# Hybrid block: forgetting attention, SSD and gated LRU, with output projection

A Trainium2 kernel in Tile, and a series of changes to it. Each change is traced through the code, then its result is given.

The kernel normalises `x`, transposes it into high and low float32r halves in `uh` and `ul`, and projects it by column groups with three matmuls per K tile, storing the results in DRAM tiles. While `g1` is open it also computes `dt`, `acs`, the forget-gate sums and other per-token constants, using a `softplus` built from `Tanh` and a series. The second phase interleaves eight attention heads, written as a generator, with 32 calls of `ssd_unit`, one per chunk of 128 tokens and group, carrying the state in `state[g]`. The last phase scales the SSD outputs, transposes them and the attention outputs, multiplies these and the LRU outputs by `w_out` and adds `x`. Tile supplies the semaphores from the tile accesses, and pools with one to six slots per tag bound how far the engines run ahead.

## The inputs

The reference program's inputs, by name, type and shape:

~~~text
x: float32 [1, 2048, 1024]
norm_g: float32 [1, 1024]
w_in: float32 [1, 1024, 5656]
q_norm_g: float32 [1, 64]
k_norm_g: float32 [1, 64]
forget_b: float32 [1, 8]
ssd_conv_w: float32 [1, 4, 1536]
ssd_conv_b: float32 [1, 1536]
ssd_dt_bias: float32 [1, 16]
ssd_a_log: float32 [1, 16]
ssd_d: float32 [1, 16]
ssd_norm_g: float32 [1, 1024]
lru_conv_w: float32 [1, 4, 512]
lru_conv_b: float32 [1, 512]
lru_w_a: float32 [1, 8, 64, 64]
lru_b_a: float32 [1, 512]
lru_w_x: float32 [1, 8, 64, 64]
lru_b_x: float32 [1, 512]
lru_lambda: float32 [1, 512]
w_out: float32 [1, 2048, 1024]
~~~

## The kernel

This version passes the check below.

~~~python
from contextlib import ExitStack
import concourse.bass as bass
import concourse.tile as tile
from concourse import mybir
from concourse.masks import make_identity
from concourse._compat import with_exitstack
F32 = mybir.dt.float32
F32R = mybir.dt.float32r
I32 = mybir.dt.int32
AF = mybir.ActivationFunctionType
ALU = mybir.AluOpType
AX = mybir.AxisListType
PSUM = bass.MemoryType.PSUM
DRAM = bass.MemoryType.DRAM
P = 128
S = 2048
D = 1024
NT = S // P
KD = D // P
EPS = 1e-6
C_Q, C_K, C_V, C_ZA, C_F, C_ZS, C_X, C_DT, C_XL, C_ZL = (
    0, 512, 1024, 1536, 2048, 2056, 3080, 4616, 4632, 5144)
NEG = -1.0e30
@with_exitstack
def hybrid_block(ctx, tc, x, norm_g, w_in, q_norm_g, k_norm_g, forget_b, ssd_conv_w, ssd_conv_b,
                 ssd_dt_bias, ssd_a_log, ssd_d, ssd_norm_g, lru_conv_w, lru_conv_b, lru_w_a,
                 lru_b_a, lru_w_x, lru_b_x, lru_lambda, w_out, out):
    nc = tc.nc
    V, A, G, T = nc.vector, nc.scalar, nc.gpsimd, nc.tensor
    dma = nc.sync.dma_start
    w_in = w_in[0]
    w_out = w_out[0]
    xf = x[0]
    of = out[0]
    cp = ctx.enter_context(tc.tile_pool(name="const", bufs=1))
    dp = ctx.enter_context(tc.tile_pool(name="dram", bufs=1, space=DRAM))
    def dram(name, shape, dt=F32):
        return dp.tile(shape, dt, name=name, tag=name)
    qk_d = {(w, u, p): dram(f"{w}{u}_d{p}", [P, S])
            for w in "qk" for u in "hl" for p in range(4)}
    v_d = [dram(f"v_d{p}", [S, 2, P]) for p in range(4)]
    za_d = [dram(f"za_d{p}", [S, P]) for p in range(4)]
    xs_d = [dram(f"xs_d{g}", [S, 512]) for g in range(2)]
    b_d = [dram(f"b_d{g}", [S, P]) for g in range(2)]
    bt_d = [dram(f"bt_d{g}", [P, S]) for g in range(2)]
    ct_d = [dram(f"ct_d{g}", [P, S]) for g in range(2)]
    zs_d = [dram(f"zs_d{g}", [S, 512]) for g in range(2)]
    acs_d = dram("acs_d", [NT, 16, P])
    c_d = dram("c_d", [8, NT, P])
    gy_d = dram("gy_d", [S, 1024])
    at_d = dram("at_d", [S, 512])
    lr_d = [dram(f"lr_d{m}", [P, S]) for m in range(4)]
    def ctile(name, shape, dt=F32):
        return cp.tile(shape, dt, name=name, tag=name)
    ident = ctile("ident", [P, P])
    make_identity(nc, ident)
    ones = ctile("ones", [P, P])
    V.memset(ones, 1.0)
    tri = ctile("tri", [P, P])
    G.affine_select(out=tri, in_=ones, pattern=[[1, P]], compare_op=ALU.is_ge, fill=0.0,
                    base=0, channel_multiplier=-1)
    cmask = ctile("cmask", [P, P])
    V.memset(cmask, 0.0)
    G.affine_select(out=cmask, in_=cmask, pattern=[[-1, P]], compare_op=ALU.is_ge, fill=-NEG,
                    base=0, channel_multiplier=1)
    fold = ctile("fold", [P, 64])
    V.tensor_copy(fold[0:64, :], ident[0:64, 0:64])
    V.tensor_copy(fold[64:128, :], ident[64:128, 64:128])
    dtb = ctile("dtb", [P, 16])
    alg = ctile("alg", [P, 16])
    fgb = ctile("fgb", [P, 8])
    drow = ctile("drow", [P, 16])
    nc.scalar.dma_start(dtb, ssd_dt_bias[0:1, :].partition_broadcast(P))
    nc.scalar.dma_start(alg, ssd_a_log[0:1, :].partition_broadcast(P))
    nc.scalar.dma_start(fgb, forget_b[0:1, :].partition_broadcast(P))
    nc.scalar.dma_start(drow, ssd_d[0:1, :].partition_broadcast(P))
    NV = 110
    cv = ctile("cv", [P, NV])
    CV = {}
    dt = ctile("dt", [P, NT, 16])
    adt = ctile("adt", [P, NT, 16])
    acs = ctile("acs", [P, NT, 16])
    eacs = ctile("eacs", [P, NT, 16])
    dec = ctile("dec", [P, NT, 16])
    etot = ctile("etot", [P, NT, 16])
    ssg = ctile("ssg", [P, NT, 2])
    lsp = ctile("lsp", [P, 4])
    nlsp = ctile("nlsp", [P, 4])
    def rsqrt(pool, y, v, n, tag):
        i1 = pool.tile([P, n], I32, name=f"{tag}_i", tag="rs_i")
        t = pool.tile([P, n], F32, name=f"{tag}_t", tag="rs_t")
        V.tensor_scalar(i1, v.bitcast(I32), 1, None, op0=ALU.logical_shift_right)
        V.tensor_scalar(y.bitcast(I32), i1, -1.0, float(0x5F3759DF), op0=ALU.mult, op1=ALU.add)
        for _ in range(4):
            V.tensor_tensor(t, y, y, op=ALU.mult)
            V.tensor_tensor(t, t, v, op=ALU.mult)
            V.tensor_scalar(t, t, -0.5, 1.5, op0=ALU.mult, op1=ALU.add)
            V.tensor_tensor(y, y, t, op=ALU.mult)
    def softplus(pool, y, xin, shape, tag):
        def tmp(nm):
            return pool.tile(shape, F32, name=f"{tag}_{nm}", tag=f"sp_{nm}_{shape[1]}")
        ax, e, d, z2, p = tmp("a"), tmp("e"), tmp("d"), tmp("z"), tmp("p")
        V.scalar_tensor_tensor(ax, xin, -1.0, xin, op0=ALU.mult, op1=ALU.max)
        A.activation(e, ax, AF.Tanh, scale=1.0 / 16.0)
        V.tensor_scalar(d, e, 1.0, None, op0=ALU.add)
        V.reciprocal(d, d)
        V.tensor_scalar(e, e, -1.0, 1.0, op0=ALU.mult, op1=ALU.add)
        V.tensor_tensor(e, e, d, op=ALU.mult)
        for _ in range(3):
            V.tensor_tensor(e, e, e, op=ALU.mult)
        V.tensor_scalar(d, e, 2.0, None, op0=ALU.add)
        V.reciprocal(d, d)
        V.tensor_tensor(e, e, d, op=ALU.mult)
        V.tensor_tensor(z2, e, e, op=ALU.mult)
        V.tensor_scalar(p, z2, 1.0 / 19.0, None, op0=ALU.mult)
        for k in (17, 15, 13, 11, 9, 7, 5, 3):
            V.scalar_tensor_tensor(p, p, 1.0 / k, z2, op0=ALU.add, op1=ALU.mult)
        V.scalar_tensor_tensor(p, p, 1.0, e, op0=ALU.add, op1=ALU.mult)
        V.tensor_scalar(ax, xin, 0.0, None, op0=ALU.max)
        V.scalar_tensor_tensor(y, p, 2.0, ax, op0=ALU.mult, op1=ALU.add)
    pb = ExitStack()
    up = pb.enter_context(tc.tile_pool(name="up", bufs=1))
    psj = pb.enter_context(tc.tile_pool(name="psj", bufs=4, space=PSUM))
    pst = pb.enter_context(tc.tile_pool(name="pst", bufs=2, space=PSUM))
    psm = pb.enter_context(tc.tile_pool(name="psm", bufs=2, space=PSUM))
    uh = [up.tile([P, S], F32R, name=f"uh{k}", tag=f"uh{k}") for k in range(KD)]
    ul = [up.tile([P, S], F32R, name=f"ul{k}", tag=f"ul{k}") for k in range(KD)]
    with tc.tile_pool(name="p0", bufs=2) as p0, tc.tile_pool(name="p01", bufs=1) as p01:
        rows = p01.tile([P, P], F32, name="rows")
        V.memset(rows, 0.0)
        r = 0
        def put(name, src, n):
            nonlocal r
            nc.scalar.dma_start(rows[r:r + n, :], src)
            CV[name] = r
            r += n
        put("ng", norm_g[0].rearrange("(k p) -> k p", p=P), 8)
        put("cw", ssd_conv_w[0].rearrange("t (k p) -> (t k) p", p=P), 48)
        put("cb", ssd_conv_b[0].rearrange("(k p) -> k p", p=P), 12)
        put("lw", lru_conv_w[0].rearrange("t (k p) -> (t k) p", p=P), 16)
        put("lb", lru_conv_b[0].rearrange("(k p) -> k p", p=P), 4)
        put("ba", lru_b_a[0].rearrange("(k p) -> k p", p=P), 4)
        put("bx", lru_b_x[0].rearrange("(k p) -> k p", p=P), 4)
        put("lam", lru_lambda[0].rearrange("(k p) -> k p", p=P), 4)
        put("sg", ssd_norm_g[0].rearrange("(k p) -> k p", p=P), 8)
        for nm, src in (("qg", q_norm_g), ("kg", k_norm_g)):
            nc.scalar.dma_start(rows[r:r + 1, 0:64], src[0:1, :])
            nc.scalar.dma_start(rows[r:r + 1, 64:128], src[0:1, :])
            CV[nm] = r
            r += 1
        assert r == NV
        pr = psm.tile([P, P], F32, name="pr", tag="pm")
        T.transpose(pr, rows, ident)
        V.tensor_copy(cv, pr[:, 0:NV])
        def c1(name, i=0):
            j = CV[name] + i
            return cv[:, j:j + 1]
        j = CV["cw"]
        V.tensor_scalar(cv[:, j:j + 60], cv[:, j:j + 60], 0.5, None, op0=ALU.mult)
        j = CV["qg"]
        V.tensor_scalar(cv[:, j:j + 1], cv[:, j:j + 1], 0.125, None, op0=ALU.mult)
        j = CV["ba"]
        V.tensor_scalar(cv[:, j:j + 4], cv[:, j:j + 4], -1.0, None, op0=ALU.mult)
        j = CV["bx"]
        V.tensor_scalar(cv[:, j:j + 4], cv[:, j:j + 4], 0.5, None, op0=ALU.mult)
        for tb in range(4):
            xt = p0.tile([P, 4, D], F32, name=f"xt{tb}", tag="xt")
            ss = p0.tile([P, 4], F32, name=f"ss{tb}", tag="ss")
            rs = p0.tile([P, 4], F32, name=f"rs{tb}", tag="rs")
            sq = p01.tile([P, D], F32, name=f"sq{tb}", tag="sq")
            for i in range(4):
                t = tb * 4 + i
                dma(xt[:, i, :], xf[t * P:(t + 1) * P, :])
                A.activation(sq, xt[:, i, :], AF.Square, accum_out=ss[:, i:i + 1])
            V.tensor_scalar(ss, ss, 1.0 / D, EPS, op0=ALU.mult, op1=ALU.add)
            rsqrt(p0, rs, ss, 4, f"r0{tb}")
            for i in range(4):
                V.tensor_scalar(xt[:, i, :], xt[:, i, :], rs[:, i:i + 1], None, op0=ALU.mult)
            for k in range(KD):
                pt = pst.tile([P, 512], F32, name=f"pu{tb}_{k}", tag="pt")
                for i in range(4):
                    T.transpose(pt[:, i * P:(i + 1) * P], xt[:, i, k * P:(k + 1) * P], ident)
                sl = slice(tb * 512, tb * 512 + 512)
                A.activation(uh[k][:, sl], pt, AF.Copy, scale=c1("ng", k))
                V.scalar_tensor_tensor(ul[k][:, sl], pt, c1("ng", k), uh[k][:, sl].bitcast(F32),
                                       op0=ALU.mult, op1=ALU.subtract)
    wp1 = pb.enter_context(tc.tile_pool(name="wp1", bufs=1))
    wp = pb.enter_context(tc.tile_pool(name="wp", bufs=2))
    gcount = [0]
    def weights(cols):
        n = sum(w for _, w in cols)
        i = gcount[0]
        gcount[0] += 1
        raw = wp1.tile([P, KD, n], F32, name=f"wr{i}", tag="wr")
        wh = wp.tile([P, KD, n], F32R, name=f"wh{i}", tag="wh")
        wl = wp.tile([P, KD, n], F32R, name=f"wl{i}", tag="wl")
        o = 0
        for c, w in cols:
            dma(raw[:, :, o:o + w], w_in[:, c:c + w].rearrange("(k p) c -> p k c", p=P))
            o += w
        for h in range(2):
            sl = slice(h * 4, h * 4 + 4)
            A.copy(wh[:, sl, :], raw[:, sl, :])
            V.tensor_tensor(wl[:, sl, :], raw[:, sl, :], wh[:, sl, :].bitcast(F32),
                            op=ALU.subtract)
        return wh, wl, n
    def proj_tok(w, t, name):
        wh, wl, n = w
        ps = psj.tile([P, 512], F32, name=name, tag="pj")
        sl = slice(t * P, t * P + P)
        for k in range(KD):
            T.matmul(ps[:, 0:n], uh[k][:, sl], wh[:, k, :], start=(k == 0), stop=False)
            T.matmul(ps[:, 0:n], uh[k][:, sl], wl[:, k, :], start=False, stop=False)
            T.matmul(ps[:, 0:n], ul[k][:, sl], wh[:, k, :], start=False, stop=(k == KD - 1))
        return ps
    def proj_ch(w, m, tb, name):
        wh, wl, n = w
        ps = psj.tile([P, 512], F32, name=name, tag="pj")
        sl = slice(tb * 512, tb * 512 + 512)
        ms = slice(m * P, m * P + P)
        for k in range(KD):
            T.matmul(ps, wh[:, k, ms], uh[k][:, sl], start=(k == 0), stop=False)
            T.matmul(ps, wh[:, k, ms], ul[k][:, sl], start=False, stop=False)
            T.matmul(ps, wl[:, k, ms], uh[k][:, sl], start=False, stop=(k == KD - 1))
        return ps
    def group_vz(pool, p, fd=None):
        cols = [(C_V + p * P, P), (C_ZA + p * P, P)]
        if p == 0:
            cols += [(C_F, 8), (C_DT, 16)]
        w = weights(cols)
        for t4 in range(4):
            vs = pool.tile([P, 4, 2, P], F32R, name=f"vs{p}_{t4}", tag="qk")
            zt = pool.tile([P, 4, P], F32, name=f"zt{p}_{t4}", tag="zt")
            for i in range(4):
                t = t4 * 4 + i
                ps = proj_tok(w, t, f"pvz{p}_{t}")
                pv = ps[:, 0:P].rearrange("p (h d) -> p h d", d=64)
                A.activation(vs[:, i, :, 0:64], pv, AF.Copy, scale=0.5)
                V.scalar_tensor_tensor(vs[:, i, :, 64:128], pv, 0.5,
                                       vs[:, i, :, 0:64].bitcast(F32), op0=ALU.mult,
                                       op1=ALU.subtract)
                th = pool.tile([P, P], F32, name=f"th{p}_{t}", tag="thz")
                A.activation(th, ps[:, P:2 * P], AF.Tanh, scale=0.5)
                V.scalar_tensor_tensor(zt[:, i, :], th, 1.0, ps[:, P:2 * P], op0=ALU.add,
                                       op1=ALU.mult)
                if p == 0:
                    V.tensor_copy(fd[:, t, :], ps[:, 256:280])
            rr = slice(t4 * 512, t4 * 512 + 512)
            dma(v_d[p][rr].rearrange("(i p) h c -> p i (h c)", p=P),
                vs.bitcast(F32).rearrange("p i h c -> p i (h c)"))
            dma(za_d[p][rr, :].rearrange("(i p) c -> p i c", p=P), zt)
    with tc.tile_pool(name="g0", bufs=2) as g0, tc.tile_pool(name="g01", bufs=1) as g01:
        fd = g01.tile([P, NT, 24], F32, name="fd")
        group_vz(g0, 0, fd)
        with tc.tile_pool(name="g1", bufs=1) as g1:
            xd = g1.tile([P, NT, 16], F32, name="xd")
            V.tensor_tensor(xd, fd[:, :, 8:24], dtb.unsqueeze(1).broadcast_to([P, NT, 16]),
                            op=ALU.add)
            softplus(g1, dt.rearrange("p a b -> p (a b)"), xd.rearrange("p a b -> p (a b)"),
                     [P, 256], "spd")
            A.activation(alg, alg, AF.Exp)
            V.tensor_scalar(alg, alg, -1.0, None, op0=ALU.mult)
            V.tensor_tensor(adt, dt, alg.unsqueeze(1).broadcast_to([P, NT, 16]), op=ALU.mult)
            adt2 = adt.rearrange("p a b -> p (a b)")
            acs2 = acs.rearrange("p a b -> p (a b)")
            pa = psm.tile([P, 512], F32, name="pacs", tag="pm")
            T.matmul(pa[:, 0:256], tri, adt2, start=True, stop=True)
            V.tensor_copy(acs2, pa[:, 0:256])
            pa = psm.tile([P, 512], F32, name="ptot", tag="pm")
            T.matmul(pa[:, 0:256], ones, adt2, start=True, stop=True)
            A.activation(eacs.rearrange("p a b -> p (a b)"), acs2, AF.Exp)
            A.activation(etot.rearrange("p a b -> p (a b)"), pa[:, 0:256], AF.Exp)
            V.tensor_tensor(dec.rearrange("p a b -> p (a b)"), pa[:, 0:256], acs2,
                            op=ALU.subtract)
            A.activation(dec, dec, AF.Exp)
            ar = g1.tile([P, 2, P], F32, name="ar")
            for h in range(2):
                pq = pst.tile([P, 512], F32, name=f"par{h}", tag="pt")
                T.transpose(pq[:, 0:P], acs2[:, h * P:(h + 1) * P], ident)
                V.tensor_copy(ar[:, h, :], pq[:, 0:P])
            dma(acs_d.rearrange("(h c) e l -> (c e) h l", h=2), ar)
            fx = g1.tile([P, NT, 8], F32, name="fx")
            V.tensor_tensor(fx, fd[:, :, 0:8], fgb.unsqueeze(1).broadcast_to([P, NT, 8]),
                            op=ALU.add)
            fx2 = fx.rearrange("p a b -> p (a b)")
            V.tensor_scalar(fx2, fx2, -1.0, None, op0=ALU.mult)
            lf = g1.tile([P, P], F32, name="lf")
            softplus(g1, lf, fx2, [P, P], "spf")
            V.tensor_scalar(lf, lf, -1.0, None, op0=ALU.mult)
            pc = psm.tile([P, 512], F32, name="pc", tag="pm")
            T.matmul(pc[:, 0:P], tri, lf, start=True, stop=True)
            cc = g1.tile([P, NT, 8], F32, name="cc")
            V.tensor_copy(cc.rearrange("p a b -> p (a b)"), pc[:, 0:P])
            pc = psm.tile([P, 512], F32, name="pc2", tag="pm")
            T.matmul(pc[:, 0:P], ones, lf, start=True, stop=True)
            tt = g1.tile([P, NT, 8], F32, name="tt")
            V.tensor_copy(tt.rearrange("p a b -> p (a b)"), pc[:, 0:P])
            for t in range(1, NT):
                V.tensor_tensor(cc[:, t, :], cc[:, t, :], tt[:, t - 1, :], op=ALU.add)
                if t < NT - 1:
                    V.tensor_tensor(tt[:, t, :], tt[:, t, :], tt[:, t - 1, :], op=ALU.add)
            pq = pst.tile([P, 512], F32, name="pct", tag="pt")
            T.transpose(pq[:, 0:P], cc.rearrange("p a b -> p (a b)"), ident)
            cr = g1.tile([P, P], F32, name="cr")
            V.tensor_copy(cr, pq[:, 0:P])
            for t in range(NT):
                nc.scalar.dma_start(c_d[:, t, :], cr[t * 8:(t + 1) * 8, :])
            ll = g1.tile([P, 4], F32, name="ll")
            j = CV["lam"]
            V.tensor_scalar(ll, cv[:, j:j + 4], -1.0, None, op0=ALU.mult)
            softplus(g1, lsp, ll, [P, 4], "spl")
            V.tensor_scalar(lsp, lsp, 8.0, None, op0=ALU.mult)
            V.tensor_scalar(nlsp, lsp, -1.0, None, op0=ALU.mult)
    def conv(pool, ps, prev, wname, bname, m, nm, ntile, acc):
        rt = pool.tile([P, 515], F32, name=f"rt{nm}", tag="rt")
        A.copy(rt[:, 3:515], ps)
        if prev is None:
            G.memset(rt[:, 0:3], 0.0)
        else:
            G.tensor_copy(rt[:, 0:3], prev[:, 512:515])
        A.activation(acc, ps, AF.Identity, scale=c1(wname, 3 * ntile + m), bias=c1(bname, m))
        for k in range(3):
            V.scalar_tensor_tensor(acc, rt[:, k:k + 512], c1(wname, k * ntile + m), acc,
                                   op0=ALU.mult, op1=ALU.add)
        return rt
    with tc.tile_pool(name="cvp", bufs=2) as pool:
        for gq in range(6):
            w = weights([(C_X + gq * 256, 256)])
            for mm in range(2):
                m = gq * 2 + mm
                prev = None
                for tb in range(4):
                    nm = f"x{m}_{tb}"
                    ps = proj_ch(w, mm, tb, f"px{nm}")
                    acc = pool.tile([P, 512], F32, name=f"acc{nm}", tag="acc")
                    prev = conv(pool, ps, prev, "cw", "cb", m, nm, 12, acc)
                    th = pool.tile([P, 512], F32, name=f"thx{nm}", tag="thx")
                    A.activation(th, acc, AF.Tanh)
                    V.scalar_tensor_tensor(acc, th, 1.0, acc, op0=ALU.add, op1=ALU.mult)
                    ts = slice(tb * 512, tb * 512 + 512)
                    if m >= 8:
                        dma((bt_d if m < 10 else ct_d)[m % 2][:, ts], acc)
                    if m < 10:
                        pt = pst.tile([P, 4, P], F32, name=f"ptx{nm}", tag="pt")
                        for i in range(4):
                            T.transpose(pt[:, i, :], acc[:, i * P:(i + 1) * P], ident)
                        st = pool.tile([P, 4, P], F32, name=f"st{nm}", tag="stx")
                        A.copy(st, pt)
                        if m < 8:
                            dst = xs_d[m // 4][ts, (m % 4) * P:(m % 4 + 1) * P]
                        else:
                            dst = b_d[m - 8][ts, :]
                        dma(dst.rearrange("(i p) c -> p i c", p=P), st)
    with tc.tile_pool(name="lp1", bufs=1) as lp1, tc.tile_pool(name="lp", bufs=2) as pool:
        wbd = {}
        HB = 1024
        for mp in range(2):
            wx = weights([(C_XL + mp * 256, 256)])
            wz = weights([(C_ZL + mp * 256, 256)])
            for mm in range(2):
                m = mp * 2 + mm
                prev = None
                hcol = None
                for nm, src in (("a", lru_w_a), ("x", lru_w_x)):
                    wt = pool.tile([P, P], F32, name=f"bd{nm}{m}", tag=f"bd{nm}")
                    G.memset(wt, 0.0)
                    for b in range(2):
                        nc.scalar.dma_start(wt[b * 64:b * 64 + 64, b * 64:b * 64 + 64],
                                            src[0, 2 * m + b])
                    wbd[nm, m] = wt
                for hb in range(2):
                    XC = lp1.tile([P, HB], F32, name=f"XC{m}_{hb}", tag="XC")
                    RA = lp1.tile([P, HB], F32, name=f"RA{m}_{hb}", tag="RA")
                    MM = lp1.tile([P, HB], F32, name=f"MM{m}_{hb}", tag="MM")
                    ZZ = lp1.tile([P, HB], F32, name=f"ZZ{m}_{hb}", tag="ZZ")
                    for b in range(2):
                        tb = hb * 2 + b
                        nm = f"l{m}_{tb}"
                        sl = slice(b * 512, b * 512 + 512)
                        ps = proj_ch(wx, mm, tb, f"pl{nm}")
                        prev = conv(pool, ps, prev, "lw", "lb", m, nm, 4, XC[:, sl])
                        pg = psm.tile([P, 512], F32, name=f"pgr{nm}", tag="pm")
                        T.matmul(pg, wbd["a", m], XC[:, sl], start=True, stop=True)
                        A.activation(RA[:, sl], pg, AF.Exp, scale=-1.0, bias=c1("ba", m))
                        V.tensor_scalar(RA[:, sl], RA[:, sl], 1.0, 3.0e38, op0=ALU.add, op1=ALU.min)
                        V.reciprocal(RA[:, sl], RA[:, sl])
                        pg = psm.tile([P, 512], F32, name=f"pgi{nm}", tag="pm")
                        T.matmul(pg, wbd["x", m], XC[:, sl], start=True, stop=True)
                        t1 = pool.tile([P, 512], F32, name=f"ti{nm}", tag="t1")
                        A.activation(t1, pg, AF.Tanh, scale=0.5, bias=c1("bx", m))
                        V.scalar_tensor_tensor(XC[:, sl], t1, 1.0, XC[:, sl], op0=ALU.add,
                                               op1=ALU.mult)
                        t2 = pool.tile([P, 512], F32, name=f"tt{nm}", tag="t1")
                        A.activation(t2, RA[:, sl], AF.Tanh, scale=lsp[:, m:m + 1])
                        A.activation(RA[:, sl], RA[:, sl], AF.Exp, scale=nlsp[:, m:m + 1])
                        A.activation(MM[:, sl], RA[:, sl], AF.Square)
                        V.scalar_tensor_tensor(MM[:, sl], MM[:, sl], 1.0, t2, op0=ALU.add,
                                               op1=ALU.mult)
                        pz = proj_ch(wz, mm, tb, f"pz{nm}")
                        t3 = pool.tile([P, 512], F32, name=f"tz{nm}", tag="t1")
                        A.activation(t3, pz, AF.Tanh, scale=0.5)
                        V.scalar_tensor_tensor(ZZ[:, sl], t3, 1.0, pz, op0=ALU.add, op1=ALU.mult)
                    A.activation(MM, MM, AF.Sqrt)
                    if hb == 0:
                        V.memset(MM[:, 0:1], 1.0)
                    V.tensor_tensor(XC, XC, MM, op=ALU.mult)
                    V.tensor_tensor_scan(MM, RA, XC, 0.0 if hcol is None else hcol,
                                         op0=ALU.mult, op1=ALU.add)
                    hcol = lp1.tile([P, 1], F32, name=f"hc{m}_{hb}", tag="hc")
                    V.tensor_copy(hcol, MM[:, HB - 1:HB])
                    V.scalar_tensor_tensor(ZZ, MM, 0.25, ZZ, op0=ALU.mult, op1=ALU.mult)
                    dma(lr_d[m][:, hb * HB:(hb + 1) * HB], ZZ)
    with tc.tile_pool(name="zp", bufs=2) as pool:
        for gq in range(4):
            w = weights([(C_ZS + gq * 256, 256)])
            for t4 in range(4):
                zt = pool.tile([P, 4, 256], F32, name=f"zs{gq}_{t4}", tag="zs")
                for i in range(4):
                    t = t4 * 4 + i
                    ps = proj_tok(w, t, f"pzs{gq}_{t}")
                    th = pool.tile([P, 256], F32, name=f"thzs{gq}_{t}", tag="thzs")
                    A.activation(th, ps[:, 0:256], AF.Tanh, scale=0.5)
                    V.scalar_tensor_tensor(zt[:, i, :], th, 1.0, ps[:, 0:256], op0=ALU.add,
                                           op1=ALU.mult)
                dst = zs_d[gq // 2][t4 * 512:(t4 + 1) * 512, (gq % 2) * 256:(gq % 2 + 1) * 256]
                dma(dst.rearrange("(i p) c -> p i c", p=P), zt)
    with tc.tile_pool(name="ap", bufs=2) as pool:
        for p in range(4):
            w = weights([(C_Q + p * P, P), (C_K + p * P, P)])
            for t4 in range(4):
                qk = pool.tile([P, 4, 256], F32, name=f"qk{p}_{t4}", tag="qk")
                ss = pool.tile([P, 16], F32, name=f"sqk{p}_{t4}", tag="sqk")
                rs = pool.tile([P, 16], F32, name=f"rqk{p}_{t4}", tag="rqk")
                for i in range(4):
                    t = t4 * 4 + i
                    ps = proj_tok(w, t, f"pqk{p}_{t}")
                    A.copy(qk[:, i, :], ps[:, 0:256])
                    sq = pool.tile([P, 256], F32, name=f"sq{p}_{t}", tag="sqq")
                    A.activation(sq, ps[:, 0:256], AF.Square)
                    V.tensor_reduce(ss[:, i * 4:(i + 1) * 4], sq.rearrange("p (h d) -> p h d", d=64),
                                    axis=AX.X, op=ALU.add)
                V.tensor_scalar(ss, ss, 1.0 / 64.0, EPS, op0=ALU.mult, op1=ALU.add)
                rsqrt(pool, rs, ss, 16, f"rk{p}{t4}")
                qv = qk.rearrange("p i (h d) -> p (i h) d", d=64)
                V.tensor_tensor(qv, qv, rs.unsqueeze(2).broadcast_to([P, 16, 64]), op=ALU.mult)
                for j, (wn, gn) in enumerate((("q", "qg"), ("k", "kg"))):
                    pt = pst.tile([P, 4, P], F32, name=f"ptq{p}_{t4}_{j}", tag="pt")
                    for i in range(4):
                        T.transpose(pt[:, i, :], qk[:, i, j * P:(j + 1) * P], ident)
                    p2 = pt.rearrange("p i c -> p (i c)")
                    sh = pool.tile([P, 512], F32R, name=f"sth{p}_{t4}_{j}", tag="sth")
                    sl = pool.tile([P, 512], F32R, name=f"stl{p}_{t4}_{j}", tag="stl")
                    A.activation(sh, p2, AF.Copy, scale=c1(gn))
                    V.scalar_tensor_tensor(sl, p2, c1(gn), sh.bitcast(F32), op0=ALU.mult,
                                           op1=ALU.subtract)
                    ts = slice(t4 * 512, (t4 + 1) * 512)
                    dma(qk_d[wn, "h", p][:, ts], sh.bitcast(F32))
                    dma(qk_d[wn, "l", p][:, ts], sl.bitcast(F32))
            if p > 0:
                group_vz(pool, p)
    pb.close()
    pcx = ExitStack()
    a1 = pcx.enter_context(tc.tile_pool(name="a1", bufs=1))
    a2 = pcx.enter_context(tc.tile_pool(name="a2", bufs=2))
    a3 = pcx.enter_context(tc.tile_pool(name="a3", bufs=3))
    a4 = pcx.enter_context(tc.tile_pool(name="a4", bufs=6))
    s1 = pcx.enter_context(tc.tile_pool(name="s1", bufs=1))
    s2 = pcx.enter_context(tc.tile_pool(name="s2", bufs=2))
    psS = pcx.enter_context(tc.tile_pool(name="psS", bufs=2, space=PSUM))
    psT = pcx.enter_context(tc.tile_pool(name="psT", bufs=3, space=PSUM))
    psO = pcx.enter_context(tc.tile_pool(name="psO", bufs=1, space=PSUM))
    psY = pcx.enter_context(tc.tile_pool(name="psY", bufs=2, space=PSUM))
    def att_head(h):
        p, b = divmod(h, 2)
        hs = slice(b * 64, b * 64 + 64)
        kh = a2.tile([P, S], F32R, name=f"kh{h}", tag="kh")
        vv = a2.tile([P, NT, P], F32R, name=f"vv{h}", tag="vv")
        cb = a2.tile([P, S], F32, name=f"cb{h}", tag="cb")
        za = a2.tile([P, NT, 64], F32, name=f"za{h}", tag="za")
        dma(kh[0:64, :].bitcast(F32), qk_d["k", "h", p][hs, :])
        dma(kh[64:128, :].bitcast(F32), qk_d["k", "l", p][hs, :])
        dma(cb, c_d[h:h + 1].rearrange("h t l -> h (t l)").partition_broadcast(P))
        dma(vv.bitcast(F32), v_d[p][:, b, :].rearrange("(t p) c -> p t c", p=P))
        dma(za, za_d[p][:, hs].rearrange("(t p) c -> p t c", p=P))
        qh = ql = None
        for sb in range(8):
            if sb % 4 == 0:
                qh = a2.tile([P, 1024], F32R, name=f"qh{h}_{sb}", tag="qh")
                ql = a2.tile([P, 1024], F32R, name=f"ql{h}_{sb}", tag="ql")
                qs = slice(sb * 256, sb * 256 + 1024)
                for u in range(2):
                    dma(qh[u * 64:u * 64 + 64, :].bitcast(F32), qk_d["q", "h", p][hs, qs])
                    dma(ql[u * 64:u * 64 + 64, :].bitcast(F32), qk_d["q", "l", p][hs, qs])
            ats = a2.tile([P, 2, 64], F32, name=f"ats{h}_{sb}", tag="ats")
            sm = a2.tile([P, 2], F32, name=f"sm{h}_{sb}", tag="sm")
            L = []
            for i in range(2):
                qt = sb * 2 + i
                n = (qt + 1) * P
                lt = a4.tile([P, S], F32, name=f"L{h}_{qt}", tag="L")
                mx = a4.tile([P, 1], F32, name=f"mx{h}_{qt}", tag="mx")
                cm = a4.tile([P, P], F32, name=f"cm{h}_{qt}", tag="cm")
                G.tensor_tensor(cm, cb[:, qt * P:(qt + 1) * P], cmask, op=ALU.add)
                qs = slice((sb % 4) * 256 + i * P, (sb % 4) * 256 + i * P + P)
                first = True
                for c0 in range(0, n, 512):
                    w = min(512, n - c0)
                    ps = psS.tile([P, 512], F32, name=f"S{h}_{qt}_{c0}", tag="S")
                    T.matmul(ps[:, 0:w], qh[:, qs], kh[:, c0:c0 + w], start=True, stop=False)
                    T.matmul(ps[:, 0:w], ql[:, qs], kh[:, c0:c0 + w], start=False, stop=True)
                    full = w if c0 + w < n else w - P
                    if full:
                        V.tensor_tensor_reduce(lt[:, c0:c0 + full], ps[:, 0:full],
                                               cb[:, c0:c0 + full], 1.0, -3.0e38 if first else mx,
                                               ALU.subtract, ALU.max, mx)
                        first = False
                    if full < w:
                        V.tensor_tensor_reduce(lt[:, c0 + full:c0 + w], ps[:, full:w], cm, 1.0,
                                               -3.0e38 if first else mx, ALU.subtract, ALU.max, mx)
                        first = False
                V.tensor_scalar(mx, mx, -1.0, None, op0=ALU.mult)
                A.activation(lt[:, 0:n], lt[:, 0:n], AF.Exp, bias=mx, accum_out=sm[:, i:i + 1])
                L.append(lt)
            V.reciprocal(sm, sm)
            po = psO.tile([P, 256], F32, name=f"O{h}_{sb}", tag="O")
            nk = sb * 2 + 2
            for kp in range(sb + 1):
                pt = psT.tile([P, 2, 256], F32, name=f"T{h}_{sb}_{kp}", tag="T")
                last = kp == sb
                for jj in range(2):
                    kt = kp * 2 + jj
                    for i in range(2):
                        if last and jj == 1 and i == 0:
                            continue
                        T.transpose(pt[:, jj, i * P:(i + 1) * P], L[i][:, kt * P:(kt + 1) * P],
                                    ident)
                ph = a3.tile([P, 2, 256], F32R, name=f"ph{h}_{sb}_{kp}", tag="ph")
                pl = a3.tile([P, 2, 256], F32R, name=f"pl{h}_{sb}_{kp}", tag="pl")
                parts = [(slice(0, 2), slice(0, 256))] if not last else [
                    (0, slice(0, 256)), (1, slice(P, 256))]
                for ja, ca in parts:
                    A.copy(ph[:, ja, ca], pt[:, ja, ca])
                    V.tensor_tensor(pl[:, ja, ca], pt[:, ja, ca], ph[:, ja, ca].bitcast(F32),
                                    op=ALU.subtract)
                for jj in range(2):
                    kt = kp * 2 + jj
                    ca = slice(P, 256) if last and jj == 1 else slice(0, 256)
                    T.matmul(po[:, ca], vv[:, kt, :], ph[:, jj, ca], start=(kt == 0), stop=False)
                    T.matmul(po[:, ca], vv[:, kt, :], pl[:, jj, ca], start=False,
                             stop=(kt == nk - 1))
            os_ = a2.tile([P, 256], F32, name=f"os{h}_{sb}", tag="os")
            A.copy(os_, po)
            pf = psY.tile([P, 512], F32, name=f"pf{h}_{sb}", tag="Y")
            for i in range(2):
                T.matmul(pf[:, i * 64:(i + 1) * 64], os_[:, i * P:(i + 1) * P], fold, start=True,
                         stop=True)
            for i in range(2):
                V.scalar_tensor_tensor(ats[:, i, :], pf[:, i * 64:(i + 1) * 64], sm[:, i:i + 1],
                                       za[:, sb * 2 + i, :], op0=ALU.mult, op1=ALU.mult)
            dma(at_d[sb * 256:(sb + 1) * 256, h * 64:(h + 1) * 64].rearrange(
                "(i p) c -> p i c", p=P), ats)
            yield
    state = [None, None]
    def ssd_unit(c, g):
        u = f"{c}_{g}"
        tsl = slice(c * P, (c + 1) * P)
        hs = slice(g * 8, g * 8 + 8)
        xs = s2.tile([P, 8, 64], F32, name=f"xs{u}", tag="xs")
        zz = s2.tile([P, 512], F32, name=f"zz{u}", tag="zz")
        bm = s2.tile([P, P], F32, name=f"bm{u}", tag="bm")
        bt = s2.tile([P, P], F32, name=f"bt{u}", tag="bt")
        ct = s2.tile([P, P], F32, name=f"ct{u}", tag="ct")
        ab = s2.tile([P, 8, P], F32, name=f"ab{u}", tag="ab")
        dma(xs.rearrange("p h d -> p (h d)"), xs_d[g][tsl, :])
        dma(zz, zs_d[g][tsl, :])
        dma(bm, b_d[g][tsl, :])
        dma(bt, bt_d[g][:, tsl])
        dma(ct, ct_d[g][:, tsl])
        dma(ab.rearrange("p h l -> p (h l)"),
            acs_d[c:c + 1, hs, :].rearrange("c h l -> c (h l)").partition_broadcast(P))
        pc = psY.tile([P, 512], F32, name=f"cb{u}", tag="Y")
        T.matmul(pc[:, 0:P], bt, ct, start=True, stop=True)
        cbm = s2.tile([P, P], F32, name=f"cbm{u}", tag="cbm")
        V.tensor_tensor(cbm, pc[:, 0:P], tri, op=ALU.mult)
        for e in range(8):
            h = g * 8 + e
            V.tensor_scalar(ab[:, e, :], ab[:, e, :], acs[:, c, h:h + 1], 0.0, op0=ALU.subtract,
                            op1=ALU.min)
        A.activation(ab, ab, AF.Exp)
        G.tensor_tensor(ab, ab, cbm.unsqueeze(1).broadcast_to([P, 8, P]), op=ALU.mult)
        xd = s2.tile([P, 8, 64], F32, name=f"xd{u}", tag="xd")
        G.tensor_tensor(xd, xs, dt[:, c, hs].unsqueeze(2).broadcast_to([P, 8, 64]), op=ALU.mult)
        py = psY.tile([P, 512], F32, name=f"py{u}", tag="Y")
        for e in range(8):
            T.matmul(py[:, e * 64:(e + 1) * 64], ab[:, e, :], xd[:, e, :], start=True, stop=True)
        y = s2.tile([P, 8, 64], F32, name=f"y{u}", tag="y")
        y2 = y.rearrange("p h d -> p (h d)")
        G.tensor_tensor(xs, xs, drow[:, hs].unsqueeze(2).broadcast_to([P, 8, 64]), op=ALU.mult)
        V.tensor_tensor(y2, py, xs.rearrange("p h d -> p (h d)"), op=ALU.add)
        if state[g] is not None:
            po = psY.tile([P, 512], F32, name=f"po{u}", tag="Y")
            T.matmul(po, ct, state[g].rearrange("p h d -> p (h d)"), start=True, stop=True)
            yo = s2.tile([P, 8, 64], F32, name=f"yo{u}", tag="yo")
            V.tensor_tensor(yo, po.rearrange("p (h d) -> p h d", d=64),
                            eacs[:, c, hs].unsqueeze(2).broadcast_to([P, 8, 64]), op=ALU.mult)
            V.tensor_tensor(y, y, yo, op=ALU.add)
        V.tensor_tensor(y2, y2, zz, op=ALU.mult)
        sq = s1.tile([P, 512], F32, name=f"sqy{u}", tag="sqy")
        A.activation(sq, y2, AF.Square, accum_out=ssg[:, c, g:g + 1])
        dma(gy_d[tsl, g * 512:(g + 1) * 512], y2)
        if c < NT - 1:
            G.tensor_tensor(xd, xd, dec[:, c, hs].unsqueeze(2).broadcast_to([P, 8, 64]),
                            op=ALU.mult)
            pn = psY.tile([P, 512], F32, name=f"pn{u}", tag="Y")
            T.matmul(pn, bm, xd.rearrange("p h d -> p (h d)"), start=True, stop=True)
            st = s2.tile([P, 8, 64], F32, name=f"st{u}", tag=f"st{g}")
            if state[g] is None:
                V.tensor_copy(st.rearrange("p h d -> p (h d)"), pn)
            else:
                G.tensor_tensor(st, state[g], etot[:, c, hs].unsqueeze(2).broadcast_to([P, 8, 64]),
                                op=ALU.mult)
                V.tensor_tensor(st.rearrange("p h d -> p (h d)"), st.rearrange("p h d -> p (h d)"),
                                pn, op=ALU.add)
            state[g] = st
    units = [(c, g) for c in range(NT) for g in range(2)]
    done = 0
    work = 0
    for h in range(8):
        for sb, _ in enumerate(att_head(h)):
            work += 4 * sb + 3
            while done < len(units) and done * 8 * 136 < work * len(units):
                ssd_unit(*units[done])
                done += 1
    while done < len(units):
        ssd_unit(*units[done])
        done += 1
    pcx.close()
    pd = ExitStack()
    wo = pd.enter_context(tc.tile_pool(name="wo", bufs=1))
    o1 = pd.enter_context(tc.tile_pool(name="o1", bufs=1))
    o2 = pd.enter_context(tc.tile_pool(name="o2", bufs=2))
    psP = pd.enter_context(tc.tile_pool(name="psP", bufs=5, space=PSUM))
    psX = pd.enter_context(tc.tile_pool(name="psX", bufs=3, space=PSUM))
    KO = 16
    woh = [wo.tile([P, D], F32R, name=f"woh{k}", tag=f"woh{k}") for k in range(KO)]
    wol = [wo.tile([P, D], F32R, name=f"wol{k}", tag=f"wol{k}") for k in range(KO)]
    def load_wo(k):
        raw = o2.tile([P, D], F32, name=f"wor{k}", tag="wor")
        dma(raw, w_out[k * P:(k + 1) * P, :])
        if 4 <= k < 12:
            A.activation(woh[k], raw, AF.Copy, scale=c1("sg", k - 4))
            V.scalar_tensor_tensor(wol[k], raw, c1("sg", k - 4), woh[k].bitcast(F32),
                                   op0=ALU.mult, op1=ALU.subtract)
        else:
            A.copy(woh[k], raw)
            V.tensor_tensor(wol[k], raw, woh[k].bitcast(F32), op=ALU.subtract)
    rg = o1.tile([P, NT * 2], F32, name="rg")
    sg2 = ssg.rearrange("p a b -> p (a b)")
    V.tensor_scalar(sg2, sg2, 1.0 / 2048.0, EPS, op0=ALU.mult, op1=ALU.add)
    rsqrt(o1, rg, sg2, NT * 2, "rg")
    V.tensor_scalar(rg, rg, 0.5, None, op0=ALU.mult)
    def mix_tile(t):
        tsl = slice(t * P, (t + 1) * P)
        mh = o2.tile([P, KO, P], F32R, name=f"mh{t}", tag="mh")
        ml = o2.tile([P, KO, P], F32R, name=f"ml{t}", tag="ml")
        at = o1.tile([P, 512], F32, name=f"at{t}", tag="at")
        gy = o1.tile([P, 1024], F32, name=f"gy{t}", tag="gy")
        lr = o1.tile([P, 4, P], F32, name=f"lr{t}", tag="lr")
        dma(at, at_d[tsl, :])
        dma(gy, gy_d[tsl, :])
        for m in range(4):
            dma(lr[:, m, :], lr_d[m][:, tsl])
        for g in range(2):
            V.tensor_scalar(gy[:, g * 512:(g + 1) * 512], gy[:, g * 512:(g + 1) * 512],
                            rg[:, t * 2 + g:t * 2 + g + 1], None, op0=ALU.mult)
        for q in range(3):
            pt = psX.tile([P, 4, P], F32, name=f"px{t}_{q}", tag="X")
            for i in range(4):
                src = at[:, i * P:(i + 1) * P] if q == 0 else gy[:, ((q - 1) * 4 + i) * P:
                                                                 ((q - 1) * 4 + i + 1) * P]
                T.transpose(pt[:, i, :], src, ident)
            A.copy(mh[:, q * 4:(q + 1) * 4, :], pt)
            V.tensor_tensor(ml[:, q * 4:(q + 1) * 4, :], pt,
                            mh[:, q * 4:(q + 1) * 4, :].bitcast(F32), op=ALU.subtract)
        A.copy(mh[:, 12:16, :], lr)
        V.tensor_tensor(ml[:, 12:16, :], lr, mh[:, 12:16, :].bitcast(F32), op=ALU.subtract)
        return mh, ml
    def mm_out(ps, mh, ml, k, n):
        cs = slice(n * 512, n * 512 + 512)
        T.matmul(ps, mh[:, k, :], woh[k][:, cs], start=(k == 0), stop=False)
        T.matmul(ps, mh[:, k, :], wol[k][:, cs], start=False, stop=False)
        T.matmul(ps, ml[:, k, :], woh[k][:, cs], start=False, stop=(k == KO - 1))
    def finish(t, pss):
        tsl = slice(t * P, (t + 1) * P)
        xr = o2.tile([P, D], F32, name=f"xr{t}", tag="xr")
        dma(xr, xf[tsl, :])
        for n in range(2):
            cs = slice(n * 512, n * 512 + 512)
            V.tensor_tensor(xr[:, cs], xr[:, cs], pss[n], op=ALU.add)
        nc.scalar.dma_start(of[tsl, :], xr)
    def acc_tiles(t):
        return [psP.tile([P, 512], F32, name=f"po{t}_{n}", tag="P") for n in range(2)]
    first = [(t, acc_tiles(t), *mix_tile(t)) for t in range(2)]
    for k in range(KO):
        load_wo(k)
        for t, pss, mh, ml in first:
            for n in range(2):
                mm_out(pss[n], mh, ml, k, n)
    for t, pss, mh, ml in first:
        finish(t, pss)
    for t in range(2, NT):
        mh, ml = mix_tile(t)
        pss = acc_tiles(t)
        for n in range(2):
            for k in range(KO):
                mm_out(pss[n], mh, ml, k, n)
        finish(t, pss)
    pd.close()
_INS = ['x', 'norm_g', 'w_in', 'q_norm_g', 'k_norm_g', 'forget_b', 'ssd_conv_w', 'ssd_conv_b',
        'ssd_dt_bias', 'ssd_a_log', 'ssd_d', 'ssd_norm_g', 'lru_conv_w', 'lru_conv_b', 'lru_w_a',
        'lru_b_a', 'lru_w_x', 'lru_b_x', 'lru_lambda', 'w_out']
_OUTS = [((1, 2048, 1024), 'float32')]
def kernel(**inputs):
    import numpy as _np
    import concourse.bacc as _bacc
    import concourse.tile as _tile
    from concourse import mybir as _mybir
    from concourse.bass_utils import run_bass_kernel_spmd as _run
    nc = _bacc.Bacc("TRN2", target_bir_lowering=False, num_devices=1)
    arrays, args = {}, []
    for name in _INS:
        a = _np.ascontiguousarray(inputs[name])
        arrays[f"in_{name}_dram"] = a
        args.append(nc.dram_tensor(f"in_{name}_dram", a.shape, _mybir.dt.from_np(a.dtype), kind="ExternalInput").ap())
    for i, (shape, dtype) in enumerate(_OUTS):
        dt = _mybir.dt.from_np(_np.dtype(dtype))
        args.append(nc.dram_tensor(f"out_{i}_dram", shape, dt, kind="ExternalOutput").ap())
    with _tile.TileContext(nc) as tc:
        hybrid_block(tc, *args)
    r = _run(nc, [arrays], core_ids=[0])
    got = tuple(r.results[0][f"out_{i}_dram"] for i in range(len(_OUTS)))
    return got[0]
~~~

## The check

Each version is built for the chip and then run in the instruction-level simulator with its race detector on. The run must end, and the outputs must be finite and agree with the reference within bounds. A version can fail by a data race (a PSUM bank conflict among them), a semaphore race, a deadlock, NaN or inf, wrong values, a read of memory that it has not written, or a refusal by the build. The simulator fills memory that was never written with NaN and refuses most reads of bytes that still belong to an earlier tile. Tile gives a tile its slot at its first write; tiles of one tag take their slots in the order in which the code first writes them, while other ready work may be reordered; a deadlock over slots is found when the kernel is built.

## Change 1, to the kernel above

~~~diff
--- before.py
+++ after.py
@@ -262,7 +262,7 @@
             V.tensor_scalar(alg, alg, -1.0, None, op0=ALU.mult)
             V.tensor_tensor(adt, dt, alg.unsqueeze(1).broadcast_to([P, NT, 16]), op=ALU.mult)
             adt2 = adt.rearrange("p a b -> p (a b)")
-            acs2 = acs.rearrange("p a b -> p (a b)")
+            acs2 = g1.tile([P, 256], F32, name="acs")
             pa = psm.tile([P, 512], F32, name="pacs", tag="pm")
             T.matmul(pa[:, 0:256], tri, adt2, start=True, stop=True)
             V.tensor_copy(acs2, pa[:, 0:256])
~~~

The change makes `acs2` a new `[P, 256]` tile of the `g1` pool, where it had been a two-dimensional view of the constant tile `acs`. Two things are to be checked: whether the pools open together with `g1` still fit in SBUF with the added tile, and whether every element of `acs` that `ssd_unit` reads has been written by an earlier instruction.

Six SBUF pools are open when `with tc.tile_pool(name="g1", bufs=1) as g1:` is reached. Per partition, with tiles rounded up to 32 bytes, `const` holds 9,312 bytes, `up` 131,072, `wp1` 8,960, `wp` 35,840, `g0` 13,312 and `g01` 1,536, together 200,032. `acs = ctile("acs", [P, NT, 16])` is still declared, so its 1,024 bytes stay in `const`. The Trainium skill's SBUF page gives about 208 KiB usable, 212,992 bytes, so at most 12,960 are left.

`g1` has one slot per tag. `xd`, `ar` and the new `acs` take 3,072 bytes; the `softplus` scratch takes 5 × (1,024 + 512 + 32) = 7,840; `fx`, `lf`, `cc`, `tt` and `cr` take 2,560; `ll` takes 32. The sum is 13,504, which is at least 544 too many, so the pool cannot be placed.

`V.tensor_copy(acs2, pa[:, 0:256])` used to fill the constant `acs` and now fills the `g1` tile. `ssd_unit` still reads `acs[:, c, h:h + 1]`, which would be unwritten memory. That second fault lies in lines after the `g1` block, whose pool already does not fit.

Verdict: the build refuses it.

Result: the version was refused by the build.

~~~text
ValueError: Not enough space for pool "g1" with 13.1875 kb per partition, max_allocated=0 in MemoryType.SB. There was 12.5 kb per partition left
  Pool allocated at kernel.py:255
  line 739, in kernel: hybrid_block(tc, *args)
~~~

## Change 2, to the kernel above

~~~diff
--- before.py
+++ after.py
@@ -78,7 +78,6 @@
     cv = ctile("cv", [P, NV])
     CV = {}
     dt = ctile("dt", [P, NT, 16])
-    adt = ctile("adt", [P, NT, 16])
     acs = ctile("acs", [P, NT, 16])
     eacs = ctile("eacs", [P, NT, 16])
     dec = ctile("dec", [P, NT, 16])
@@ -98,7 +97,7 @@
             V.tensor_tensor(y, y, t, op=ALU.mult)
     def softplus(pool, y, xin, shape, tag):
         def tmp(nm):
-            return pool.tile(shape, F32, name=f"{tag}_{nm}", tag=f"sp_{nm}_{shape[1]}")
+            return pool.tile(shape, F32, name=f"{tag}_{nm}", tag=f"sp_{nm}")
         ax, e, d, z2, p = tmp("a"), tmp("e"), tmp("d"), tmp("z"), tmp("p")
         V.scalar_tensor_tensor(ax, xin, -1.0, xin, op0=ALU.mult, op1=ALU.max)
         A.activation(e, ax, AF.Tanh, scale=1.0 / 16.0)
@@ -260,8 +259,9 @@
                      [P, 256], "spd")
             A.activation(alg, alg, AF.Exp)
             V.tensor_scalar(alg, alg, -1.0, None, op0=ALU.mult)
+            adt2 = g1.tile([P, 256], F32, name="adt")
+            adt = adt2.rearrange("p (a b) -> p a b", b=16)
             V.tensor_tensor(adt, dt, alg.unsqueeze(1).broadcast_to([P, NT, 16]), op=ALU.mult)
-            adt2 = adt.rearrange("p a b -> p (a b)")
             acs2 = acs.rearrange("p a b -> p (a b)")
             pa = psm.tile([P, 512], F32, name="pacs", tag="pm")
             T.matmul(pa[:, 0:256], tri, adt2, start=True, stop=True)
@@ -582,10 +582,9 @@
         T.matmul(pc[:, 0:P], bt, ct, start=True, stop=True)
         cbm = s2.tile([P, P], F32, name=f"cbm{u}", tag="cbm")
         V.tensor_tensor(cbm, pc[:, 0:P], tri, op=ALU.mult)
-        for e in range(8):
-            h = g * 8 + e
-            V.tensor_scalar(ab[:, e, :], ab[:, e, :], acs[:, c, h:h + 1], 0.0, op0=ALU.subtract,
-                            op1=ALU.min)
+        G.tensor_tensor(ab, ab, acs[:, c, hs].unsqueeze(2).broadcast_to([P, 8, P]),
+                        op=ALU.subtract)
+        V.tensor_scalar(ab, ab, 0.0, None, op0=ALU.min)
         A.activation(ab, ab, AF.Exp)
         G.tensor_tensor(ab, ab, cbm.unsqueeze(1).broadcast_to([P, 8, P]), op=ALU.mult)
         xd = s2.tile([P, 8, 64], F32, name=f"xd{u}", tag="xd")
@@ -603,8 +602,8 @@
             yo = s2.tile([P, 8, 64], F32, name=f"yo{u}", tag="yo")
             V.tensor_tensor(yo, po.rearrange("p (h d) -> p h d", d=64),
                             eacs[:, c, hs].unsqueeze(2).broadcast_to([P, 8, 64]), op=ALU.mult)
-            V.tensor_tensor(y, y, yo, op=ALU.add)
-        V.tensor_tensor(y2, y2, zz, op=ALU.mult)
+            G.tensor_tensor(y, y, yo, op=ALU.add)
+        G.tensor_tensor(y2, y2, zz, op=ALU.mult)
         sq = s1.tile([P, 512], F32, name=f"sqy{u}", tag="sqy")
         A.activation(sq, y2, AF.Square, accum_out=ssg[:, c, g:g + 1])
         dma(gy_d[tsl, g * 512:(g + 1) * 512], y2)
~~~

The change moves `adt` from the constant pool to `g1`, drops the shape from the `softplus` tags, and moves the subtraction on `ab` and two operations on `y` to GpSimd. Two things are to be checked: whether each `softplus` scratch tile is finished with before the next call's tile takes its slot, and whether every operand of the moved operations is in SBUF and already written.

`softplus` runs three times in `g1`, at widths 256, 128 and 4, taking one tile each of `sp_a`, `sp_e`, `sp_d`, `sp_z` and `sp_p`, one slot per tag. A call ends with `V.scalar_tensor_tensor(y, p, 2.0, ax, op0=ALU.mult, op1=ALU.add)`, whose output is `dt`, `lf` or `lsp`, never scratch. The next call's first writes stand after that line, so each slot is free in turn. Five slots of 1,024 bytes replace 7,840 bytes, which covers the 1,024 of `adt2`. Both matmuls that read `adt2` lie inside the `g1` block.

The moved operations touch `ab`, `acs`, `y`, `yo` and `zz`, all from `s2` or `const`. The Trainium skill's PSUM page bars GpSimd from PSUM, and `py` and `po` are still read by VectorE. `dma` fills `ab` and `zz`; `V.tensor_copy(acs2, pa[:, 0:256])` fills all 256 columns of `acs`; VectorE writes `y` and `yo` above the addition, which chunk 0 skips. Tile turns each of these writes into a wait, so every operand is present.

Verdict: it passes the check.

Result: the version passed the check.

## Change 3, to the kernel above

~~~diff
--- before.py
+++ after.py
@@ -260,8 +260,9 @@
                      [P, 256], "spd")
             A.activation(alg, alg, AF.Exp)
             V.tensor_scalar(alg, alg, -1.0, None, op0=ALU.mult)
+            adt2 = g1.tile([P, 256], F32, name="adt")
+            adt = adt2.rearrange("p (a b) -> p a b", b=16)
             V.tensor_tensor(adt, dt, alg.unsqueeze(1).broadcast_to([P, NT, 16]), op=ALU.mult)
-            adt2 = adt.rearrange("p a b -> p (a b)")
             acs2 = acs.rearrange("p a b -> p (a b)")
             pa = psm.tile([P, 512], F32, name="pacs", tag="pm")
             T.matmul(pa[:, 0:256], tri, adt2, start=True, stop=True)
~~~

The change computes `adt` in a new `[P, 256]` tile of `g1`, through a three-dimensional view, and leaves the constant pool's `adt` declaration in place. Two things are to be checked: whether all reads of `adt` and `adt2` reach the new tile while `g1` is open, and whether the pools open at that point fit in SBUF with both tiles counted.

`adt` is rebound to a view of `adt2` before `V.tensor_tensor(adt, dt, alg.unsqueeze(1).broadcast_to([P, NT, 16]), op=ALU.mult)`, which writes 16 × 16 = 256 columns. The readers are the `tri` and `ones` matmuls, both on `adt2` and both inside the `g1` block. The first place holds.

For the second, a pool reserves slots for each tag requested of it, so `adt = ctile("adt", [P, NT, 16])` keeps 1,024 bytes in `const`. The open pools take 9,312 (`const`), 131,072 (`up`), 8,960 (`wp1`), 35,840 (`wp`), 13,312 (`g0`) and 1,536 (`g01`) bytes per partition, 200,032 in all. Against the 208 KiB that the Trainium skill's SBUF page counts as usable, at most 12,960 bytes remain.

`g1` now needs 3,072 for `xd`, `ar` and `adt`, 7,840 for fifteen `softplus` tiles in three widths, 2,560 for `fx`, `lf`, `cc`, `tt` and `cr`, and 32 for `ll`. That is 13,504 bytes, at least 544 above the room left, and the build cannot place `g1`.

Verdict: the build refuses it.

Result: the version was refused by the build.

~~~text
ValueError: Not enough space for pool "g1" with 13.1875 kb per partition, max_allocated=0 in MemoryType.SB. There was 12.5 kb per partition left
  Pool allocated at kernel.py:255
  line 740, in kernel: hybrid_block(tc, *args)
~~~

## Change 4, on top of change 2

~~~diff
--- before.py
+++ after.py
@@ -582,9 +582,10 @@
         T.matmul(pc[:, 0:P], bt, ct, start=True, stop=True)
         cbm = s2.tile([P, P], F32, name=f"cbm{u}", tag="cbm")
         V.tensor_tensor(cbm, pc[:, 0:P], tri, op=ALU.mult)
-        G.tensor_tensor(ab, ab, acs[:, c, hs].unsqueeze(2).broadcast_to([P, 8, P]),
-                        op=ALU.subtract)
-        V.tensor_scalar(ab, ab, 0.0, None, op0=ALU.min)
+        for e in range(8):
+            h = g * 8 + e
+            V.tensor_scalar(ab[:, e, :], ab[:, e, :], acs[:, c, h:h + 1], 0.0, op0=ALU.subtract,
+                            op1=ALU.min)
         A.activation(ab, ab, AF.Exp)
         G.tensor_tensor(ab, ab, cbm.unsqueeze(1).broadcast_to([P, 8, P]), op=ALU.mult)
         xd = s2.tile([P, 8, 64], F32, name=f"xd{u}", tag="xd")
@@ -734,7 +735,7 @@
     for i, (shape, dtype) in enumerate(_OUTS):
         dt = _mybir.dt.from_np(_np.dtype(dtype))
         args.append(nc.dram_tensor(f"out_{i}_dram", shape, dt, kind="ExternalOutput").ap())
-    with _tile.TileContext(nc) as tc:
+    with _tile.TileContext(nc, schedule_with_timeline_sim=True) as tc:
         hybrid_block(tc, *args)
     r = _run(nc, [arrays], core_ids=[0])
     got = tuple(r.results[0][f"out_{i}_dram"] for i in range(len(_OUTS)))
~~~

The change restores the per-head VectorE loop that subtracts `acs` from `ab` and clamps it, and passes `schedule_with_timeline_sim=True` to the `TileContext`. Two things are to be checked: whether the order this scheduler picks lets every tile obtain its slot without a cycle of waits, and whether the GpSimd operations on `y` and `y2` stay ordered between their VectorE producers and the `Square` that reads `y2`.

Tiles of one tag are first written in code order under either scheduler. In `ssd_unit` the `s2` tags have two slots, and `ab`, `y`, `yo` and `zz` end within their unit. `st{g}` is carried, but chunk c's tile is last read in chunk c+1, ahead of chunk c+2's first write. The two `psY` slots serve `pc`, `py`, `po`, `pn` and `pf`, each read before the next is written. Carried tiles elsewhere also fit: `prev` beside `rt` in two slots, `wx` beside `wz` in two, four of five `psP` tiles, `mh` and `ml` in two of two. Each slot's last access stands in the code ahead of the write that reuses it, so the earliest unissued instruction can always proceed, and no circle forms.

`V.tensor_tensor(y2, py, xs.rearrange("p h d -> p (h d)"), op=ALU.add)` writes `y`, since `y2` is its view. GpSimd then adds `yo`, except in chunk 0, and multiplies by `zz`; `Square` and the `gy_d` store read `y2` afterwards. Tile tracks these accesses on one tile and puts a wait at each engine crossing, so the order holds.

Verdict: it passes the check.

Result: the version passed the check.

## Change 5, to the kernel above

~~~diff
--- before.py
+++ after.py
@@ -582,10 +582,9 @@
         T.matmul(pc[:, 0:P], bt, ct, start=True, stop=True)
         cbm = s2.tile([P, P], F32, name=f"cbm{u}", tag="cbm")
         V.tensor_tensor(cbm, pc[:, 0:P], tri, op=ALU.mult)
-        for e in range(8):
-            h = g * 8 + e
-            V.tensor_scalar(ab[:, e, :], ab[:, e, :], acs[:, c, h:h + 1], 0.0, op0=ALU.subtract,
-                            op1=ALU.min)
+        G.tensor_tensor(ab, ab, acs[:, c, hs].unsqueeze(2).broadcast_to([P, 8, P]),
+                        op=ALU.subtract)
+        V.tensor_scalar(ab, ab, 0.0, None, op0=ALU.min)
         A.activation(ab, ab, AF.Exp)
         G.tensor_tensor(ab, ab, cbm.unsqueeze(1).broadcast_to([P, 8, P]), op=ALU.mult)
         xd = s2.tile([P, 8, 64], F32, name=f"xd{u}", tag="xd")
~~~

The change replaces eight per-head VectorE instructions on `ab` with one GpSimd subtraction of a broadcast `acs` slice and one VectorE `min` over the whole tile. Two things are to be checked: whether `acs[:, c, hs]` broadcast to `[P, 8, P]` pairs each head with its own column, and whether the subtraction, the clamp and the `Exp` run in that order on `ab`.

`hs` is `slice(g * 8, g * 8 + 8)`, so `acs[:, c, hs]` is a `[P, 8]` slice whose element e is column `g * 8 + e`, the `h` of the former loop. `unsqueeze(2).broadcast_to([P, 8, P])` repeats that value along the last axis, over the 128 tokens of `ab[:, e, :]`. Each head therefore subtracts its own column on its own partition. `acs` lies in `const`, and `V.tensor_copy(acs2, pa[:, 0:256])` has filled all 16 × 16 columns.

`ab` is loaded by `dma`, rewritten in place by GpSimd, clamped in place by `V.tensor_scalar(ab, ab, 0.0, None, op0=ALU.min)`, read and written by the `Exp`, and then multiplied by `cbm`. Every step reads the tile that the step above wrote, so Tile records a dependency at each and emits a wait between the engines. The clamp keeps the exponent at or below 0, so the `Exp` does not overflow.

All operands of the subtraction are in SBUF. The diff adds no tile, and the two `ab` slots are still released by the eight `py` matmuls of their unit.

Verdict: it passes the check.

Result: the version passed the check.

## Change 6, on top of change 2

~~~diff
--- before.py
+++ after.py
@@ -602,8 +602,8 @@
             yo = s2.tile([P, 8, 64], F32, name=f"yo{u}", tag="yo")
             V.tensor_tensor(yo, po.rearrange("p (h d) -> p h d", d=64),
                             eacs[:, c, hs].unsqueeze(2).broadcast_to([P, 8, 64]), op=ALU.mult)
-            G.tensor_tensor(y, y, yo, op=ALU.add)
-        G.tensor_tensor(y2, y2, zz, op=ALU.mult)
+            V.tensor_tensor(y, y, yo, op=ALU.add)
+        V.tensor_tensor(y2, y2, zz, op=ALU.mult)
         sq = s1.tile([P, 512], F32, name=f"sqy{u}", tag="sqy")
         A.activation(sq, y2, AF.Square, accum_out=ssg[:, c, g:g + 1])
         dma(gy_d[tsl, g * 512:(g + 1) * 512], y2)
@@ -734,7 +734,7 @@
     for i, (shape, dtype) in enumerate(_OUTS):
         dt = _mybir.dt.from_np(_np.dtype(dtype))
         args.append(nc.dram_tensor(f"out_{i}_dram", shape, dt, kind="ExternalOutput").ap())
-    with _tile.TileContext(nc) as tc:
+    with _tile.TileContext(nc, schedule_with_timeline_sim=True) as tc:
         hybrid_block(tc, *args)
     r = _run(nc, [arrays], core_ids=[0])
     got = tuple(r.results[0][f"out_{i}_dram"] for i in range(len(_OUTS)))
~~~

The change returns the addition of `yo` and the multiplication by `zz` to VectorE, and passes `schedule_with_timeline_sim=True` to the `TileContext`. Two things are to be checked: whether the GpSimd subtraction on `ab` stays ordered between the load of `ab` and the VectorE `min`, and whether the order this scheduler picks lets every tile obtain its slot without a cycle of waits.

`dma(ab.rearrange("p h l -> p (h l)"),` fills all 8 × 128 columns of `ab`. GpSimd then subtracts `acs[:, c, hs]` in place, VectorE takes the `min` in place, ScalarE the `Exp`, GpSimd multiplies by `cbm`, and eight matmuls read the result. Each access is to the same tile, so Tile makes it depend on the write above and places a wait on the producer's semaphore. A scheduler may choose only among ready instructions, so the subtraction stays between load and `min`.

For slots, tiles of one tag are first written in code order. The `s2` tags hold two tiles: `ab` of unit n ends with its `py` matmuls, before unit n+2 loads. `st{g}` of chunk c ends in chunk c+1. The two `psY` slots take `pc`, `py`, `po`, `pn` and `pf`, each read before its successor is written; `rt` needs its current and previous tile, two of two; `wx` and `wz` take two of two, and `first` holds four of five `psP` tiles and two of two `mh` and `ml`. Every release thus precedes, in the code, the write that waits for it. The earliest unissued instruction always has its slot, and no circle of waits exists.

Verdict: it passes the check.

Result: the version passed the check.
